# A change to a kernel

A Trainium2 kernel in raw Bass. Each change is traced through the code before it is run; then its result is given, and at the end why.

## The inputs

From the reference program:

~~~python
D_MODEL = 1024
BATCH = 1
SEQ = 512
DEPTH = 1
D_A = D_MODEL
K_A = 3
D_B = D_MODEL
K_B = 31
N_MEM = 256
N_HEADS = 4
HEAD_DIM = D_MODEL // N_HEADS
D_ATT = N_HEADS * HEAD_DIM
N_BRANCH = 3
D_FF = 2816
K_F = 3
EPS = 1e-6
IN_SPLITS = (3 * D_A, 3 * D_A + 2 * D_B, 3 * D_A + 2 * D_B + D_ATT)
D_IN = 3 * D_A + 2 * D_B + D_ATT + N_BRANCH * D_MODEL
N_MIXERS = 4
NEG = -1e30
BIG = 1e30
T5_BUCKETS = 32
T5_MAX_DIST = 128
ATTN_HEADS = 16
HEAD_DIM_2 = D_MODEL // ATTN_HEADS
KV_HEADS = 4
GQA = ATTN_HEADS // KV_HEADS
Q_BLOCK = 128
SWA_WINDOW = 128
RWKV_HEAD = 64
RWKV_HEADS = D_MODEL // RWKV_HEAD
RWKV_LORA_W = 64
RWKV_LORA_A = 64
RWKV_GN_EPS = 64e-5
NSA_CMP_LEN = 32
NSA_CMP_STRIDE = 16
NSA_CMP_HIDDEN = 128
NSA_SEL_LEN = 64
NSA_TOPK = 16
NSA_WINDOW = 512
NSA_SEL_QCHUNK = 64
LRU_WIDTH = 1280
LRU_BLOCKS = 16
LRU_BLOCK = LRU_WIDTH // LRU_BLOCKS
LRU_C = 8.0
CONV_WIDTH = 4
_drawn_inputs = setup_inputs
def setup_inputs(seed=0):
    out = dict(first_inputs(seed))
    for name, value in second_inputs(seed + 1).items():
        if name != "x":
            out[name + "_2"] = value
    return out
def setup_inputs(seed=0):
    import zlib
    import numpy as np
    out = dict(_drawn_inputs(seed))
    spreads = {}
    factors = {'norm_mix_g': 2.859,
     'norm_mem_g': 8.0,
     'b_gate': 8.0,
     'conv_b_bias': 4.177,
     'ln_b_g': 7.733,
     'ln_b_b': 8.0,
     'norm_ffn_g': 4.333,
     'norm_final_g': 2.913,
     'norm_g_2': 5.023,
     'a_sinks_2': 33.825}
    for name, (base, spread) in spreads.items():
        noise = np.random.default_rng([zlib.crc32(name.encode()), seed]).standard_normal(out[name].shape)
        drawn = base * np.exp(spread * noise) if base else spread * noise
        out[name] = __import__('jax').numpy.asarray(drawn.astype(out[name].dtype))
    for name, factor in factors.items():
        out[name] = (out[name] * factor).astype(out[name].dtype)
    return out
~~~

## The kernel

This version passes the check below. Parts that the changes do not touch are left out, as marked.

~~~python
from contextlib import ExitStack
import concourse.bass as bass
from concourse import mybir
F32 = mybir.dt.float32
F32R = mybir.dt.float32r
ALU = mybir.AluOpType
ACT = mybir.ActivationFunctionType
AX_X = mybir.AxisListType.X
P = 128
SEQ = 512
D = 1024
KT = D // P
MEM = 256
TAPS = 31
F_TILES = 22
HEADS_A, HEADS_B, KV_B = 4, 16, 4
WINDOW = 128
EPS = 1e-6
NEG = -1e30
UNIT = KT * P
SLOTS = 4
R_KV = 0
R_LONG = 4
R_Q = 8
R_SHORT = 10
R_MIX_A = 16
R_MIX_C = 20
R_MIX_B = 24
R_OUT = 28
R_UP = 30
R_DOWN = 41
R_QKV = 47
R_Z = 50
R_LAST = 52
ROUNDS = 54
DOWN_SKIPS = 4
X_TILES = (6, 7, 9, 10, 11, 13, 14, 15)
CONV_Q = 6
CONV_SHORT = 108
CONV_A = 5
CONV_ENDS = 3
LN_MEAN = 4
LN_CENTRE = {5: (0, 1), 6: (2, 3), 7: (4, 5), 8: (6, 7)}
LN_TOTAL = 9
LN_ROOT = 10
LN_TILES = {11: (0, 1), 12: (2, 3), 13: (4, 5), 14: (6, 7)}
Z_BANK = 3
PARAMS = {}
# ... lines 49 to 54 left out
N_PARAMS = _at
N_MEM, N_X, N_LN, N_FFN, N_FINAL, N_LAST = range(6)
def build(nc, weights, x, mem, params, consts, table, onehot, out):
    with ExitStack() as ctx:
        base = 16512
        top = [0]
        def sb(name, shape, dt, kb=None):
            n = 4
            for v in shape[1:]:
                n *= v
            if kb is None:
                at = TEMPS + top[0]
                top[0] += (n + 31) // 32 * 32
            else:
                at = int(kb * 1024)
            return nc.alloc_sbuf_tensor_at(name, shape, dt, offset=base + at)
        TEMPS = 185 * 1024
        def sem(name):
            return ctx.enter_context(nc.semaphore(name))
        raw = [sb(f"w_raw{s}", [P, UNIT], F32, 4 * s) for s in range(SLOTS)]
        w_high = sb("w_high", [P, SLOTS, UNIT], F32R, 16)
# ... lines 76 to 144 left out
        def col(name, j):
            return par[:, bass.ds(j + PARAMS[name], 1)]
        acc = ctx.enter_context(nc.psum_tensor("acc", [P, SLOTS, SEQ], F32))
        side = ctx.enter_context(nc.psum_tensor("side", [P, 4, SEQ], F32))
        strip_dram = nc.dram_tensor("strip_dram", [HEADS_B, 3 * P], F32, kind="Internal")
        rows_dram = nc.dram_tensor("rows_dram", [P, HEADS_B * 3 * P], F32, kind="Internal")
# ... lines 151 to 153 left out
        unit_done = sem("unit_done")
# ... lines 155 to 234 left out
        stored = sem("stored")
        def uses(m, s):
            if not isinstance(m, int) or m < R_QKV:
                return m
            if m < R_LAST:
                return m - DOWN_SKIPS
            return R_Z - DOWN_SKIPS + m - R_LAST + (KT if s == Z_BANK else 0)
        def at_least(eng, s, n):
            if not isinstance(n, int) or n > 0:
                eng.wait_ge(s, n)
        def older(step):
            return sum(1 for t in range(step) if t % 8 >= 2)
        GATE_EARLY = {10: 0, 11: 1, 12: 2, 13: 3}
        def take_window(act, it):
            p, n = it // 4, it % 4
            act.wait_ge(sw_pv, it + 1)
            act.activation(o2[:, 4 * p:4 * p + 4, n * P:(n + 1) * P],
                           acc[:, 2, :].rearrange("p (r c) -> p r c", r=4), ACT.Copy).then_inc(sw_out, 1)
        block = ctx.enter_context(nc.Block())
        @block.sync
        def _(sp):
            for i in range(2):
                sp.dma_start(mem_in[:, 4 * i:4 * i + 4, :], mem[:, 4 * i:4 * i + 4, :]).then_inc(mem_landed[i], 16)
            for s in range(SLOTS):
                sp.dma_start(raw[s][:, :], weights[s]).then_inc(landed[s], 16)
            for i in range(2):
                sp.dma_start(x_in[:, 4 * i:4 * i + 4, :], x[:, 4 * i:4 * i + 4, :]).then_inc(x_landed[i], 16)
            with sp.Fori(1, ROUNDS) as m:
                for s in range(SLOTS):
                    sp.wait_ge(weight_low, 4 * m + (s - 3))
                    sp.dma_start(raw[s][:, :], weights[4 * m + s]).then_inc(landed[s], 16)
            for j in range(KT):
                sp.wait_ge(result_ready, j + 1)
                sp.dma_start(out[:, j, :], result[:, j, :]).then_inc(stored, 16)
            sp.wait_ge(stored, 16 * KT)
        @block.gpsimd
        def _(pool):
            pool.memset(long_u[:, :, 0:1], 0.0).then_inc(pads_set, 1)
            pool.memset(conv_sum, 0.0).then_inc(pads_set, 1)
            pool.wait_ge(ln_low, KT)
            pool.dma_start(x1[:, :, :], x).then_inc(x_again, 16)
            pool.wait_ge(unit_done, 4 * R_DOWN)
            pool.dma_start(table_sb[:, :], table).then_inc(tables_landed, 16)
            pool.dma_start(onehot_sb[:, :], onehot[0:32, :]).then_inc(tables_landed, 16)
            pool.dma_start(neg_sb[:, :], onehot[32:48, :]).then_inc(tables_landed, 16)
            pool.wait_ge(strip_ready, 1)
            pool.dma_start(strip_dram[:, :], strip[:, :]).then_inc(strip_stored, 16)
            pool.wait_ge(strip_stored, 16)
            row = HEADS_B * 3 * P
            pool.dma_start(rows_dram[:, :], bass.AP(strip_dram, 0, [[0, P], [1, row]])).then_inc(strip_stored, 16)
            pool.wait_ge(strip_stored, 32)
            toeplitz = bass.AP(rows_dram, P - 1, [[row - 1, P], [3 * P, HEADS_B], [1, 2 * P]])
            pool.dma_start(bias[:, :, :], toeplitz).then_inc(bias_landed, 16)
            pool.wait_ge(bias_landed, 16)
        @block.scalar
        def _(act):
            def round_high(m, s):
                if isinstance(m, int) and m >= ROUNDS:
                    return
                act.wait_ge(landed[s], 16 * m + 16)
                at_least(act, unit_done, 4 * m + (s - 3))
                act.activation(w_high[:, s, :], raw[s][:, :], ACT.Copy).then_inc(weight_high, 1)
            def ahead(m, s):
                round_high(m + (s + 2) // 4, (s + 2) % 4)
            def squares(norm, k, src, width, *waits):
                n = KT * norm + k
                for w in waits:
                    act.wait_ge(*w)
                at_least(act, square_added, n - 1)
                act.activation(square[:, k % 2, 0:width], src, ACT.Square).then_inc(squared, 1)
            def root(norm, n=SEQ // P):
                act.wait_ge(recip_done, norm + 1)
                act.activation(root_col[:, 0:n], stat_col[:, 0:n], ACT.Sqrt).then_inc(root_done, 1)
            def high_tiles(first, high, width):
                for k in range(KT):
                    act.wait_ge(scaled, first + k + 1)
                    act.activation(high[:, k, :], part[:, k % 2, 0:width], ACT.Copy).then_inc(act_high, 1)
            def gate_of(m, half, bias_col=None):
                act.wait_ge(unit_done, 4 * m + (2 * half + 1))
                at_least(act, taken[2 * half + 1], m)
                act.activation(gate[:, half, :], acc[:, 2 * half, :], ACT.Sigmoid,
                               bias=0.0 if bias_col is None else bias_col).then_inc(taken[2 * half], 1)
            def x_high(k):
                act.wait_ge(scaled, KT + k + 1)
                act.activation(h_high[:, k, :], part[:, k % 2, :], ACT.Copy).then_inc(act_high, 1)
# ... lines 320 to 328 left out
            for m in range(R_KV, R_LONG):
                for s in range(SLOTS):
# ... lines 331 to 334 left out
                    if m < 2:
                        act.wait_ge(unit_done, 4 * m + s + 1)
                        act.activation(k_mem[:, 4 * m + s, :], acc[:, s, 0:MEM], ACT.Copy).then_inc(taken[s], 1)
                    elif s % 2 == 1:
                        act.wait_ge(unit_done, 4 * m + s + 1)
                        at = 4 * P * (m - 2) + 2 * P * (s // 2)
                        for t in range(2):
# ... lines 342 to 352 left out
            with act.Fori(R_Q, R_SHORT) as m:
                for s in range(SLOTS):
                    ahead(m, s)
                    act.wait_ge(unit_done, 4 * m + (s + 1))
                    act.activation(q[:, 4 * m + (s - 4 * R_Q), :], acc[:, s, :], ACT.Copy,
                                   scale=1.0 / 16).then_inc(taken[s], 1)
            def attend(head, stage):
                if stage == 1:
                    act.wait_ge(scores_done, head + 1)
                    act.wait_ge(row_max, head + 1)
                    for t in range(4):
                        act.activation(probs[:, t, :], side[:, t // 2, MEM * (t % 2):MEM * (t % 2) + MEM], ACT.Exp,
                                       bias=small[:, 0, t:t + 1], accum_out=small[:, 1, t:t + 1])\
                           .then_inc(exp_done, 1)
                if stage == 4:
                    act.wait_ge(probs_turned, head + 1)
                    at_least(act, pv_done, head)
                    act.activation(probs_t[:, 0, :], side[:, 2, :], ACT.Copy).then_inc(turned_act, 1)
                if stage == 0 and head:
                    head -= 1
                    act.wait_ge(pv_done, head + 1)
                    for d in range(2):
                        act.activation(o_high[:, 2 * head + d, :], side[:, d, :], ACT.Copy)\
                           .then_inc(o_high_done, 1)
            def short_body(i):
                for e in range(12):
                    m, s, tile, what = 3 * i + (R_SHORT + e // 4), e % 4, 4 * i + e // 3, e % 3
                    ahead(m, s)
                    attend(2 * i + e // 6, e % 6)
                    if what == 0:
                        act.wait_ge(unit_done, 4 * m + (s + 1))
                        at_least(act, short_step, 4 * tile - 3)
                        if tile == 0:
                            act.wait_ge(taken[1], R_SHORT)
                        act.activation(short_c, acc[:, s, :], ACT.Copy).then_inc(taken[s], 1)
                    if what == 2:
                        act.wait_ge(short_step, 4 * tile + 4)
                        act.activation(ya_high[:, tile, :], part[:, e // 3 % 2, :], ACT.Copy)\
                           .then_inc(short_high, 1)
            for i in range(2):
                short_body(i)
            attend(HEADS_A, 0)
            def mix_round(m, first, branch, extra=None):
                for s in range(SLOTS):
                    ahead(m, s)
                    if s % 2 == 1:
                        gate_of(m, s // 2, col("gate_b", 2 * m + (s // 2 - 2 * first + KT * branch)))
                    if extra:
                        extra(m, s)
            def merge_high(m, s):
                if s % 2 == 1:
                    j = 2 * m + (s // 2 - 2 * R_MIX_B)
                    act.wait_ge(merge_done, j + (KT + 1))
                    act.activation(m_high[:, j, :], merged[:, j, :], ACT.Copy).then_inc(merged_high, 1)
# ... lines 407 to 423 left out
            with act.Fori(R_MIX_B, R_OUT) as m:
                mix_round(m, R_MIX_B, 1, merge_high)
            def residual_round(m, first, norm, src):
                for s in range(SLOTS):
                    ahead(m, s)
                    n = 4 * m + (s - 4 * first)
                    act.wait_ge(taken[s], uses(first, s) + 1 + (m - first))
                    at_least(act, square_added, n + (KT * norm - 1))
                    act.activation(square[:, s % 2, :], src[:, n, :], ACT.Square).then_inc(squared, 1)
# ... lines 433 to 436 left out
            def up_round(m):
                for s in range(SLOTS):
                    ahead(m, s)
                    half = s // 2
                    j = 2 * m + (half - 2 * R_UP)
                    w = 3 * j + (3 * F_TILES * (s % 2) + 2)
                    act.wait_ge(unit_done, 4 * m + (s + 1))
                    at_least(act, ffn_mul, 2 * m + (half - 2 * R_UP - 1))
                    act.activation(ffn_y[s], acc[:, s, :], ACT.Copy, scale=col("ffn_w", w)).then_inc(ffn_first, 1)
                    if s % 2 == 1:
                        act.wait_ge(taken[s - 1], m + 1)
                        act.activation(ffn_y[s - 1], ffn_y[s - 1], ACT.Silu).then_inc(ffn_silu, 1)
                        act.wait_ge(ffn_mul, j + 1)
                        act.activation(f_high[:, j, :], part[:, half, :], ACT.Copy).then_inc(ffn_high, 1)
            up_round(R_UP)
            with act.Fori(R_UP + 1, R_DOWN) as m:
                up_round(m)
            def down_body(i):
                for e in range(12):
                    m, s, n = 3 * i + (R_DOWN + e // 4), e % 4, 4 * i + e // 3
                    ahead(m, s)
                    if e % 3 == 2:
                        act.wait_ge(taken[e // 3], i + (R_DOWN + 1))
                        at_least(act, square_added, n + (KT * N_FINAL - 1))
                        act.activation(square[:, e // 3 % 2, :], x2[:, n, :], ACT.Square).then_inc(squared, 1)
                        at_least(act, gained_added, n - 1)
                        act.activation(gate[:, e // 3 % 2, :], x2[:, n, :], ACT.Square, scale=col("g_final", n))\
                           .then_inc(gained_squared, 1)
# ... lines 465 to 470 left out
            for m in range(R_QKV, R_QKV + 2):
                for s in range(SLOTS):
                    ahead(m, s)
                    act.wait_ge(unit_done, 4 * m + s + 1)
                    act.activation(q2[:, 4 * (m - R_QKV) + s, :], acc[:, s, :], ACT.Copy, scale=1.0 / 8)\
                       .then_inc(taken[s], 1)
            m = R_QKV + 2
            for s in range(SLOTS):
                ahead(m, s)
                if s == 2:
                    continue
                act.wait_ge(unit_done, 4 * m + s + 1)
                if s < 2:
                    act.activation(k2[:, s, :], acc[:, s, :], ACT.Copy).then_inc(taken[s], 1)
                else:
                    for t in range(2):
                        act.activation(v2[:, 2 * t:2 * t + 2, :],
                                       acc[:, 2 + t, :].rearrange("p (a c) -> p a c", a=2), ACT.Copy)\
                           .then_inc(taken[2 + t], 1)
            def exps(step):
                lo = 0 if step % 8 >= 2 else P
                pr, sm = sw_probs[step % 3], sw_small[step % 3]
                act.wait_ge(sw_minus, step + 1)
                act.wait_ge(sw_step, 6 * step + 6)
                for r in range(4):
                    act.activation(pr[:, r, lo:], pr[:, r, lo:], ACT.Exp, bias=sm[:, 0, r:r + 1],
                                   accum_out=sm[:, 1, r:r + 1]).then_inc(sw_exp, 1)
                act.activation(sm[:, 2, :], sm[:, 2, :], ACT.Exp).then_inc(sw_exp, 1)
            def silus(tiles):
                for k in tiles:
                    act.activation(z[:, k, :], z[:, k, :], ACT.Silu).then_inc(z_silu, 1)
            for step in range(3):
                exps(step)
            for step in range(2 * KT):
                if step % 2 == 0:
                    ahead(R_Z + step // 8, step // 2 % 4)
                act.wait_ge(sw_turned, step + 1)
                at_least(act, sw_pv, (step - 3) // 2 + 1)
                act.activation(sw_probs_t[step % 3][:, 1, :], acc[:, 1, :], ACT.Copy).then_inc(sw_turned_act, 1)
                if step + 3 < 2 * KT:
                    exps(step + 3)
                if step % 2 == 1:
                    j = step // 2
                    act.wait_ge(unit_done, 4 * R_Z + j + 1)
                    act.activation(z[:, j, :], acc[:, Z_BANK, :], ACT.Copy).then_inc(taken[Z_BANK], 1)
                    act.wait_ge(taken[Z_BANK], uses(R_Z, 0) + j + 1)
                    if j:
                        take_window(act, j - 1)
                if step == min(GATE_EARLY) - 1:
                    silus(range(4))
                if step in GATE_EARLY:
                    k = GATE_EARLY[step]
                    act.wait_ge(gated, k + 1)
                    act.activation(o2_high[:, k, :], part[:, k % 2, :], ACT.Copy).then_inc(gated_high, 1)
            take_window(act, KT - 1)
            silus(range(4, KT))
            for k in range(4, KT):
                act.wait_ge(gated, k + 1)
                act.activation(o2_high[:, k, :], part[:, k % 2, :], ACT.Copy).then_inc(gated_high, 1)
            for m in range(R_LAST, ROUNDS):
                residual_round(m, R_LAST, N_LAST, x3)
            root(N_LAST)
        @block.tensor
        def _(pe):
            def product(m, s, moving, width=SEQ, blocks=range(KT), bank=None, first=True, last=True,
                        used=None, ready=None):
                bank = s if bank is None else bank
                pe.wait_ge(weight_low, 4 * m + (s + 1))
                if first:
                    at_least(pe, taken[bank], uses(m, bank) if used is None else used)
                for b, k in enumerate(blocks):
                    if ready:
                        pe.wait_ge(ready[0], ready[1] + k + 1)
                    for w, v in ((w_high, 0), (w_high, 1), (w_low, 0)):
                        mm = pe.matmul(acc[:, bank, 0:width], w[:, s, b * P:(b + 1) * P], moving[v][:, k, :],
                                       start=first and b == 0 and w is w_high and v == 0,
                                       stop=last and b == len(blocks) - 1 and w is w_low)
                mm.then_inc(unit_done, 1)
            def two(m, s, moving, ready, width=SEQ):
                for i in range(2):
                    pe.wait_ge(weight_low, 4 * m + (s + i + 1))
                    at_least(pe, taken[s + i], uses(m, s + i))
                for k in range(KT):
                    pe.wait_ge(ready[0], ready[1] + k + 1)
                    for i in range(2):
                        for w, v in ((w_high, 0), (w_high, 1), (w_low, 0)):
                            mm = pe.matmul(acc[:, s + i, 0:width], w[:, s + i, k * P:(k + 1) * P],
                                           moving[v][:, k, :], start=k == 0 and w is w_high and v == 0,
                                           stop=k == KT - 1 and w is w_low)
                        if k == KT - 1:
                            mm.then_inc(unit_done, 1)
            def rows(m, s, still, tiles):
                pe.wait_ge(weight_low, 4 * m + (s + 2))
                for i in range(2):
                    at_least(pe, taken[s + i], uses(m, s + i))
                half = tiles // 2
                for t in range(tiles):
                    at = 2 * P * (t % half)
                    for k in range(KT):
                        for v, w in ((0, w_high), (0, w_low), (1, w_high)):
                            mm = pe.matmul(acc[:, s + t // half, at:at + 2 * P], still[v][:, k, t * P:(t + 1) * P],
                                           w[:, s:s + 2, k * P:(k + 1) * P], start=k == 0 and v == 0 and w is w_high,
                                           stop=k == KT - 1 and v == 1)
                mm.then_inc(unit_done, 2)
            def total(norm, width):
                pe.wait_ge(square_added, KT * (norm + 1))
                for t in range(width // P):
                    mm = pe.matmul(side[:, 3, t:t + 1], sum_sq[:, t * P:(t + 1) * P], ones[:, 0:1],
                                   start=True, stop=True)
                mm.then_inc(stat_done, 1)
            def spread(norm, width):
                pe.wait_ge(root_done, norm + 1)
                for t in range(width // P):
                    mm = pe.matmul(side[:, 3, t * P:(t + 1) * P], root_col[:, t:t + 1].broadcast_to((P, P)), ident,
                                   start=True, stop=True)
                mm.then_inc(rstd_ready, 1)
            h = (h_high, h_low)
            memory = (mem_high, mem_low)
# ... lines 589 to 592 left out
            for s in range(2, SLOTS):
                product(0, s, memory, MEM)
            total(N_X, SEQ)
            for s in range(SLOTS):
                product(1, s, memory, MEM)
                if s == 1:
                    spread(N_X, SEQ)
# ... lines 600 to 603 left out
            for s in range(2, SLOTS):
                product(R_LONG, s, h)
            with pe.Fori(R_LONG + 1, R_SHORT) as m:
                for s in range(SLOTS):
                    product(m, s, h)
            def attend(head, stage):
                if stage == 0:
                    for s in range(SLOTS):
                        pe.wait_ge(taken[s], R_SHORT)
                    at_least(pe, o_low_done, 2 * head)
                    for t in range(4):
                        for d in range(2):
                            mm = pe.matmul(side[:, t // 2, MEM * (t % 2):MEM * (t % 2) + MEM],
                                           q[:, 2 * head + d, t * P:(t + 1) * P], k_mem[:, 2 * head + d, :],
                                           start=d == 0, stop=d == 1)
                    mm.then_inc(scores_done, 1)
                if stage == 3:
                    pe.wait_ge(probs_ready, 4 * head + 4)
                    at_least(pe, turned_act, head)
                    at_least(pe, turned_dve, head)
                    for t in range(4):
                        for b in range(2):
                            mm = pe.transpose(side[:, 2 + b, t * P:(t + 1) * P], probs[:, t, b * P:(b + 1) * P],
                                              ident)
                    mm.then_inc(probs_turned, 1)
                if stage == 5:
                    pe.wait_ge(turned_act, head + 1)
                    pe.wait_ge(turned_dve, head + 1)
                    for d in range(2):
                        for b in range(2):
                            mm = pe.matmul(side[:, d, :], v_mem[:, b, (2 * head + d) * P:(2 * head + d + 1) * P],
                                           probs_t[:, b, :], start=b == 0, stop=b == 1)
                    mm.then_inc(pv_done, 1)
            for i in range(2):
                for e in range(12):
                    m, s = 3 * i + R_SHORT + e // 4, e % 4
                    product(m, s, h)
                    attend(2 * i + e // 6, e % 6)
            pe.wait_ge(short_low, KT)
            def mix_round(m, moving):
                for s in range(SLOTS):
                    product(m, s, h if s % 2 == 0 else moving)
            with pe.Fori(R_MIX_A, R_MIX_C) as m:
                mix_round(m, (ya_high, ya_low))
            pe.wait_ge(o_low_done, KT)
            for m in range(R_MIX_C, R_MIX_B):
                for s in range(SLOTS):
                    product(m, s, h if s % 2 == 0 else (o_high, o_low))
                    i = 4 * (m - R_MIX_C) + s
                    if i == LN_MEAN:
                        pe.wait_ge(conv_step, 32 * KT)
                        pe.matmul(side[:, 2, :], ones, conv_sum, start=True, stop=True).then_inc(mean_done, 1)
                    if i == LN_TOTAL:
                        total(N_LN, SEQ)
                    if i == LN_ROOT:
                        spread(N_LN, SEQ)
            product(R_MIX_B, 0, h)
            product(R_MIX_B, 1, (yb_high, yb_low), ready=(ln_low, 0))
            product(R_MIX_B, 2, h)
            product(R_MIX_B, 3, (yb_high, yb_low))
            with pe.Fori(R_MIX_B + 1, R_OUT) as m:
                mix_round(m, (yb_high, yb_low))
            two(R_OUT, 0, (m_high, m_low), (merged_low, 0))
            for s in range(2, SLOTS):
                product(R_OUT, s, (m_high, m_low))
            for s in range(SLOTS):
                product(R_OUT + 1, s, (m_high, m_low))
            total(N_FFN, SEQ)
            spread(N_FFN, SEQ)
            two(R_UP, 0, h, (act_low, 2 * KT))
            for s in range(2, SLOTS):
                product(R_UP, s, h)
            with pe.Fori(R_UP + 1, R_DOWN) as m:
                for s in range(SLOTS):
                    product(m, s, h)
            def down_body(i):
                for e in range(12):
                    m, s = 3 * i + (R_DOWN + e // 4), e % 4
                    blocks = (range(0, 8), range(8, 15), range(15, 22))[e % 3]
                    if e < 3:
                        pe.wait_ge(ffn_low, blocks[-1] + 1)
                    product(m, s, (f_high, f_low), blocks=blocks, bank=e // 3, first=e % 3 == 0,
                            last=e % 3 == 2, used=i + R_DOWN)
            down_body(0)
            pe.wait_ge(tables_landed, 48)
            pe.matmul(side[0:HEADS_B, 2, 0:3 * P], table_sb[:, :], onehot_sb[:, :], start=True, stop=True)\
              .then_inc(strip_done, 1)
            down_body(1)
            total(N_FINAL, SEQ)
            pe.wait_ge(gained_added, KT)
            for t in range(SEQ // P):
                mm = pe.matmul(side[:, 2, t:t + 1], sum_gained[:, t * P:(t + 1) * P], ones[:, 0:1],
                               start=True, stop=True)
            mm.then_inc(gained_stat, 1)
            pe.wait_ge(root2_done, 1)
            for t in range(SEQ // P):
                mm = pe.matmul(side[:, 2, t * P:(t + 1) * P], root_col[:, 4 + t:5 + t].broadcast_to((P, P)), ident,
                               start=True, stop=True)
            mm.then_inc(rstd2_ready, 1)
            xn = (xn_high, xn_low)
            two(R_QKV, 0, xn, (act_low, 3 * KT))
            spread(N_FINAL, SEQ)
            for s in range(2, SLOTS):
                product(R_QKV, s, xn)
            for s in range(SLOTS):
                product(R_QKV + 1, s, xn)
            for s in range(2):
                product(R_QKV + 2, s, xn)
            rows(R_QKV + 2, 2, xn, 4)
            def window_of(step):
                g, n = 2 * (step // 8) + step % 2, step % 8 // 2
                return g, g // 2, 64 * (g % 2), n, (0, 1) if n else (1,)
            def scores(step):
                g, p, at, n, blocks = window_of(step)
                at_least(pe, sw_step, 6 * (step - 2) + 4)
                for r in range(4):
                    mm = pe.matmul(side[:, 2 * (step % 2) + r // 2, MEM * (r % 2) + P * blocks[0]:MEM * (r % 2) + MEM],
                                   q2[at:at + 64, 4 * p + r, n * P:(n + 1) * P],
                                   k2[at:at + 64, p, (n - 1 + blocks[0]) * P:(n + 1) * P], start=True, stop=True)
                mm.then_inc(sw_scores, 1)
            def turn(step):
                blocks = window_of(step)[4]
                pe.wait_ge(sw_ready, step + 1)
                at_least(pe, sw_turned_act, step)
                at_least(pe, sw_turned_dve, older(step))
                for b in blocks:
                    for r in range(4):
                        mm = pe.transpose(acc[:, b, r * P:(r + 1) * P], sw_probs[step % 3][:, r, b * P:(b + 1) * P],
                                          ident)
                mm.then_inc(sw_turned, 1)
            def outputs(it):
                step = 2 * it
                n, blocks = window_of(step)[3:]
                pe.wait_ge(sw_turned_act, step + 2)
                at_least(pe, sw_turned_dve, older(step + 2))
                at_least(pe, sw_out, it)
                for b in blocks:
                    for e in range(2):
                        g, _, at = window_of(step + e)[:3]
                        mm = pe.matmul(acc[at:at + 64, 2, :], v2[:, n - 1 + b, g * 64:(g + 1) * 64],
                                       sw_probs_t[(step + e) % 3][:, b, :], start=b == blocks[0], stop=b == 1)
                mm.then_inc(sw_pv, 1)
            for s in range(SLOTS):
                pe.wait_ge(taken[s], uses(R_Z, s))
            for step in range(3):
                scores(step)
            for step in range(2 * KT):
                turn(step)
                if step % 2 == 0:
                    j = step // 2
                    product(R_Z + j // 4, j % 4, xn, bank=Z_BANK, used=uses(R_Z, 0) + j)
                if step + 3 < 2 * KT:
                    scores(step + 3)
                if step % 2 == 1:
                    outputs(step // 2)
            pe.wait_ge(sw_out, KT)
            two(R_LAST, 0, (o2_high, o2_low), (gated_low, 0))
            for s in range(2, SLOTS):
                product(R_LAST, s, (o2_high, o2_low))
            for s in range(SLOTS):
                product(R_LAST + 1, s, (o2_high, o2_low))
            total(N_LAST, SEQ)
            spread(N_LAST, SEQ)
        @block.vector
        def _(dve):
            def take_low(m, s):
                if isinstance(m, int) and m >= ROUNDS:
                    return
                dve.wait_ge(weight_high, 4 * m + (s + 1))
                dve.tensor_tensor(w_low[:, s, :], raw[s][:, :], w_high[:, s, :].bitcast(F32), ALU.subtract)\
                   .then_inc(weight_low, 1)
            def ahead(m, s):
                take_low(m + (s + 2) // 4, (s + 2) % 4)
            def clear_sum(n):
                dve.memset(sum_sq[:, :], 0.0).then_inc(sum_cleared, 1)
            def add_square(norm, k, slot, width=SEQ):
                n = k + KT * norm
                dve.wait_ge(squared, n + 1)
                at_least(dve, square_added, n)
                dve.wait_ge(sum_cleared, norm + 1)
                dve.tensor_tensor(sum_sq[:, 0:width], sum_sq[:, 0:width], square[:, slot, 0:width], ALU.add)\
                   .then_inc(square_added, 1)
            def mean_square(norm, width):
                n = width // P
                dve.wait_ge(stat_done, norm + 1)
                dve.tensor_scalar(stat_col[:, 0:n], side[:, 3, 0:n], 1.0 / D, EPS, ALU.mult, ALU.add)\
                   .then_inc(stat_read, 1)
                dve.wait_ge(stat_read, norm + 1)
                dve.reciprocal(stat_col[:, 0:n], stat_col[:, 0:n]).then_inc(recip_done, 1)
                clear_sum(norm + 1)
            def scale_tile(first, k, src, gain, width):
                dve.scalar_tensor_tensor(part[:, k % 2, 0:width], src, col(gain, k), side[:, 3, 0:width],
                                         ALU.mult, ALU.mult).then_inc(scaled, 1)
            def low_tile(first, k, high, low, width):
                dve.wait_ge(act_high, first + k + 1)
                dve.tensor_tensor(low[:, k, :], part[:, k % 2, 0:width], high[:, k, :].bitcast(F32), ALU.subtract)\
                   .then_inc(act_low, 1)
            def scale_all(norm, first, src, gain, high, low, width):
                dve.wait_ge(rstd_ready, norm + 1)
                for k in range(KT):
                    at_least(dve, act_low, first + k - 1)
                    scale_tile(first, k, src[:, k, :], gain, width)
                    if k:
                        low_tile(first, k - 1, high, low, width)
                low_tile(first, KT - 1, high, low, width)
            taps = list(range(1, TAPS)) + [0]
            def conv(tile, ops):
# ... lines 811 to 838 left out
            for m in range(R_KV, R_LONG):
                for s in range(SLOTS):
                    ahead(m, s)
                    if m == 0:
                        add_square(N_X, 2 * s, 0)
                        add_square(N_X, 2 * s + 1, 1)
                    if m == 1 and s == 0:
                        mean_square(N_X, SEQ)
                    if 4 * m + s in X_TILES:
# ... lines 848 to 851 left out
            with dve.Fori(R_LONG, R_Q) as m:
                for s in range(SLOTS):
                    ahead(m, s)
                    if s % 2 == 1:
                        half = s // 2
                        dve.wait_ge(taken[s - 1], m + 1)
                        dve.wait_ge(unit_done, 4 * m + (s + 1))
                        dve.tensor_tensor(long_u[:, 2 * m + (half - 2 * R_LONG), 1:SEQ + 1], acc[:, s, :],
                                          gate[:, half, :], ALU.mult).then_inc(taken[s], 1)
            dve.wait_ge(pads_set, 2)
            for s in (1, 3):
                dve.wait_ge(taken[s], R_Q)
            steps = TAPS + 1
            def conv_by(n, at=[0]):
                while at[0] < n:
                    conv(at[0] // steps, [at[0] % steps])
                    at[0] += 1
            for m in range(R_Q, R_SHORT):
                for s in range(SLOTS):
                    ahead(m, s)
                    conv_by(CONV_Q * (4 * (m - R_Q) + s + 1))
            def attend(head, stage):
                if stage == 1:
                    dve.wait_ge(scores_done, head + 1)
                    dve.tensor_reduce(small[:, 0, :], side[:, 0:2, :].rearrange("p a (b c) -> p (a b) c", b=2),
                                      AX_X, ALU.max, negate=True).then_inc(row_max, 1)
                if stage == 2:
                    dve.wait_ge(exp_done, 4 * head + 4)
                    dve.reciprocal(small[:, 2, :], small[:, 1, :]).then_inc(recip_rows, 1)
                    dve.wait_ge(recip_rows, head + 1)
                    for t in range(4):
                        dve.tensor_scalar(probs[:, t, :], probs[:, t, :], small[:, 2, t:t + 1], None, ALU.mult)\
                           .then_inc(probs_ready, 1)
                if stage == 4:
                    dve.wait_ge(probs_turned, head + 1)
                    at_least(dve, pv_done, head)
                    dve.tensor_copy(probs_t[:, 1, :], side[:, 3, :]).then_inc(turned_dve, 1)
                if stage == 0 and head:
                    head -= 1
                    dve.wait_ge(pv_done, head + 1)
                    for d in range(2):
                        dve.wait_ge(o_high_done, 2 * head + (d + 1))
                        dve.tensor_tensor(o_low[:, 2 * head + d, :], side[:, d, :],
                                          o_high[:, 2 * head + d, :].bitcast(F32), ALU.subtract)\
                           .then_inc(o_low_done, 1)
            def short_body(i):
                for e in range(12):
                    m, s, t, what = 3 * i + (R_SHORT + e // 4), e % 4, e // 3, e % 3
                    tile = 4 * i + t
                    ahead(m, s)
                    attend(2 * i + e // 6, e % 6)
                    n = 4 * tile
                    if what == 1:
                        dve.wait_ge(taken[(s - 1) % 4], m + (1 if s else 0))
                        dve.wait_ge(unit_done, 4 * m + (s + 1))
                        at_least(dve, short_step, n)
                        dve.tensor_tensor(short_t, acc[:, s, :], short_c, ALU.mult).then_inc(short_step, 1)
                        dve.wait_ge(short_step, n + 1)
                        dve.tensor_scalar(short_y, short_t, col("short_w", 3 * tile + 2), None, ALU.mult)\
                           .then_inc(short_step, 1)
                        for shift in (1, 2):
                            dve.wait_ge(short_step, n + 1 + shift)
                            ins = dve.scalar_tensor_tensor(
                                square[:, 0, shift:SEQ], gate[:, 1, 0:SEQ - shift],
                                col("short_w", 3 * tile + (2 - shift)), square[:, 0, shift:SEQ], ALU.mult, ALU.add)
                            ins.then_inc(short_step if shift == 1 else taken[s], 1)
                    if what == 2:
                        dve.wait_ge(unit_done, 4 * m + (s + 1))
                        dve.wait_ge(taken[(s - 1) % 4], m + (1 if s else 0))
                        at_least(dve, short_low, tile - 1)
                        dve.tensor_tensor(part[:, t % 2, :], acc[:, s, :], short_y, ALU.mult).then_inc(short_step, 1)
                        dve.wait_ge(short_step, n + 4)
                        dve.memset(small[:, 5, 0:1], 0.0).then_inc(taken[s], 1)
                        dve.wait_ge(short_high, tile + 1)
                        dve.tensor_tensor(ya_low[:, tile, :], part[:, t % 2, :], ya_high[:, tile, :].bitcast(F32),
                                          ALU.subtract).then_inc(short_low, 1)
                    conv_by(8 * CONV_Q + (12 * i + e + 1) * CONV_SHORT // 24)
            for i in range(2):
                short_body(i)
            attend(HEADS_A, 0)
            def mix_round(m, first, kind, extra=None):
                for s in range(SLOTS):
                    ahead(m, s)
                    if s % 2 == 1:
                        half = s // 2
                        j = 2 * m + (half - 2 * first)
                        dve.wait_ge(taken[s - 1], m + 1)
                        dve.wait_ge(unit_done, 4 * m + (s + 1))
                        if kind == 0:
                            dve.tensor_tensor(merged[:, j, :], acc[:, s, :], gate[:, half, :], ALU.mult)\
                               .then_inc(taken[s], 1)
                        else:
                            dve.tensor_tensor(gate[:, half, :], acc[:, s, :], gate[:, half, :], ALU.mult)\
                               .then_inc(merge_part, 1)
                            dve.wait_ge(merge_part, j + (KT * (kind - 1) + 1))
                            dve.tensor_tensor(merged[:, j, :], merged[:, j, :], gate[:, half, :], ALU.add)\
                               .then_inc(merge_done, 1)
                            dve.wait_ge(merge_done, j + (KT * (kind - 1) + 1))
                            dve.memset(small[:, 5, 0:1], 0.0).then_inc(taken[s], 1)
                    if extra:
                        extra(m, s)
            def conv_part(m, s):
                conv_by(8 * CONV_Q + CONV_SHORT + CONV_A * (4 * (m - R_MIX_A) + s + 1))
            for m in range(R_MIX_A, R_MIX_C):
                mix_round(m, R_MIX_A, 0, conv_part)
            def ln_work(m, s):
                i = 4 * (m - R_MIX_C) + s
                if i <= CONV_ENDS:
                    rest = steps * KT - 8 * CONV_Q - CONV_SHORT - 16 * CONV_A
                    conv_by(steps * KT - rest * (CONV_ENDS - i) // (CONV_ENDS + 1))
                if i == LN_MEAN:
                    dve.wait_ge(mean_done, 1)
                    dve.tensor_scalar(mean, side[:, 2, :], 1.0 / D, None, ALU.mult).then_inc(mean_read, 1)
                    dve.wait_ge(mean_read, 1)
                if i in LN_CENTRE:
                    for k in LN_CENTRE[i]:
# ... lines 968 to 985 left out
            def merge_low(m, s):
                if s % 2 == 1:
                    j = 2 * m + (s // 2 - 2 * R_MIX_B)
                    dve.wait_ge(merged_high, j + 1)
                    dve.tensor_tensor(m_low[:, j, :], merged[:, j, :], m_high[:, j, :].bitcast(F32), ALU.subtract)\
                       .then_inc(merged_low, 1)
            with dve.Fori(R_MIX_B, R_OUT) as m:
                mix_round(m, R_MIX_B, 2, merge_low)
            dve.wait_ge(x_again, 16)
            def residual_round(m, first, norm, dst, src):
                for s in range(SLOTS):
                    ahead(m, s)
                    n = 4 * m + (s - 4 * first)
                    dve.wait_ge(unit_done, 4 * m + (s + 1))
                    dve.tensor_tensor(dst[:, n, :], acc[:, s, :], src[:, n, :], ALU.add).then_inc(taken[s], 1)
                    add_square(norm, n, s % 2)
            with dve.Fori(R_OUT, R_UP) as m:
# ... lines 1003 to 1005 left out
            def up_round(m):
                for s in range(SLOTS):
                    ahead(m, s)
                    half = s // 2
                    j = 2 * m + (half - 2 * R_UP)
                    w = 3 * j + 3 * F_TILES * (s % 2)
                    dve.wait_ge(ffn_first, 4 * m + (s + 1 - 4 * R_UP))
                    y = ffn_y[s]
                    dve.scalar_tensor_tensor(y[:, 1:SEQ], acc[:, s, 0:SEQ - 1], col("ffn_w", w + 1), y[:, 1:SEQ],
                                             ALU.mult, ALU.add).then_inc(ffn_step, 1)
                    dve.wait_ge(ffn_step, 4 * m + (s + 1 - 4 * R_UP))
                    dve.scalar_tensor_tensor(y[:, 2:SEQ], acc[:, s, 0:SEQ - 2], col("ffn_w", w), y[:, 2:SEQ],
                                             ALU.mult, ALU.add).then_inc(taken[s], 1)
                    if s % 2 == 1:
                        dve.wait_ge(taken[s], m + 1)
                        dve.wait_ge(ffn_silu, j + 1)
                        at_least(dve, ffn_low, j - 1)
                        dve.tensor_tensor(part[:, half, :], ffn_y[s - 1], y, ALU.mult).then_inc(ffn_mul, 1)
                        dve.wait_ge(ffn_high, j + 1)
                        dve.tensor_tensor(f_low[:, j, :], part[:, half, :], f_high[:, j, :].bitcast(F32),
                                          ALU.subtract).then_inc(ffn_low, 1)
            up_round(R_UP)
            with dve.Fori(R_UP + 1, R_DOWN) as m:
                up_round(m)
            def down_body(i):
                for e in range(12):
                    m, s, n = 3 * i + (R_DOWN + e // 4), e % 4, 4 * i + e // 3
                    ahead(m, s)
                    if e % 3 == 2:
                        dve.wait_ge(unit_done, 4 * m + (s + 1))
                        dve.tensor_tensor(x2[:, n, :], acc[:, e // 3, :], x1[:, n, :], ALU.add)\
                           .then_inc(taken[e // 3], 1)
# ... lines 1038 to 1085 left out
            def biased(step):
# ... lines 1087 to 1099 left out
                dve.wait_ge(sw_step, 6 * step + 5)
                dve.tensor_scalar(sm[:, 0, :], sm[:, 5, :], -1.0, None, ALU.mult).then_inc(sw_minus, 1)
                dve.tensor_tensor(sm[:, 2, :], sink, sm[:, 5, :], ALU.subtract).then_inc(sw_step, 1)
            def normalised(step):
                lo = 0 if step % 8 >= 2 else P
                pr, sm = sw_probs[step % 3], sw_small[step % 3]
                dve.wait_ge(sw_exp, 5 * step + 5)
                dve.tensor_tensor(sm[:, 4, :], sm[:, 1, :], sm[:, 2, :], ALU.add).then_inc(sw_sum, 1)
                dve.wait_ge(sw_sum, step + 1)
                dve.reciprocal(sm[:, 4, :], sm[:, 4, :]).then_inc(sw_recip, 1)
                dve.wait_ge(sw_recip, step + 1)
                dve.tensor_tensor(pr[:, :, lo:], pr[:, :, lo:],
                                  sm[:, 4, :].unsqueeze(2).broadcast_to((P, 4, 2 * P - lo)), ALU.mult)\
                   .then_inc(sw_ready, 1)
            def gate_tile(k):
                dve.wait_ge(z_silu, k + 1)
                dve.wait_ge(sw_out, 4 * (k // 4) + 4)
                at_least(dve, gated_low, k - 1)
                dve.tensor_tensor(part[:, k % 2, :], o2[:, k, :], z[:, k, :], ALU.mult).then_inc(gated, 1)
            def gated_low_of(k):
                dve.wait_ge(gated_high, k + 1)
                dve.tensor_tensor(o2_low[:, k, :], part[:, k % 2, :], o2_high[:, k, :].bitcast(F32), ALU.subtract)\
                   .then_inc(gated_low, 1)
# ... lines 1123 to 1126 left out
            for step in range(2 * KT):
                if step % 2 == 0:
                    ahead(R_Z + step // 8, step // 2 % 4)
                if step % 8 >= 2:
                    dve.wait_ge(sw_turned, step + 1)
                    at_least(dve, sw_pv, (step - 3) // 2 + 1)
                    dve.tensor_copy(sw_probs_t[step % 3][:, 0, :], acc[:, 0, :]).then_inc(sw_turned_dve, 1)
                if step + 1 < 2 * KT:
                    normalised(step + 1)
# ... lines 1136 to 1166 left out
def kernel(**inputs):
# ... lines 1168 to 1171 left out
    def units(w):
        n = w.shape[1] // P
        return w.reshape(KT, P, n, P).transpose(2, 1, 0, 3).reshape(n, P, UNIT)
    def pairs(u, v):
        return np.stack([u, v], 1).reshape(-1, P, UNIT)
# ... lines 1177 to 1197 left out
    def channels(t):
        return np.ascontiguousarray(t.reshape(-1, KT, P).transpose(2, 1, 0))
    def cols(t):
        t = np.atleast_2d(t)
        return t.reshape(t.shape[0], -1, P).transpose(2, 1, 0).reshape(P, -1)
# ... lines 1203 to 1218 left out
    args = [nc.dram_tensor(n, v.shape, mybir.dt.from_np(v.dtype), kind="ExternalInput").ap()
            for n, v in arrays.items()]
    out = nc.dram_tensor("out", (P, KT, SEQ), F32, kind="ExternalOutput").ap()
# ... lines 1222 to 1226 left out
~~~

## The check

Each version is built for the chip and then run in the instruction-level simulator with its race detector on. The run must end, and the outputs must be finite and agree with the reference within bounds. A version can fail by a data race, a semaphore race, a deadlock, NaN or inf, wrong values, a read of memory that it has not written, or a refusal by the build. The simulator fills memory that was never written with NaN and refuses most reads of bytes that still belong to an earlier tile.

## Change 1, to the kernel above

~~~diff
--- before.py
+++ after.py
@@ -507,6 +507,8 @@
                 act.wait_ge(sw_turned, step + 1)
                 at_least(act, sw_pv, (step - 3) // 2 + 1)
                 act.activation(sw_probs_t[step % 3][:, 1, :], acc[:, 1, :], ACT.Copy).then_inc(sw_turned_act, 1)
+                if step % 2 == 0 and step:
+                    take_window(act, step // 2 - 1)
                 if step + 3 < 2 * KT:
                     exps(step + 3)
                 if step % 2 == 1:
@@ -514,8 +516,6 @@
                     act.wait_ge(unit_done, 4 * R_Z + j + 1)
                     act.activation(z[:, j, :], acc[:, Z_BANK, :], ACT.Copy).then_inc(taken[Z_BANK], 1)
                     act.wait_ge(taken[Z_BANK], uses(R_Z, 0) + j + 1)
-                    if j:
-                        take_window(act, j - 1)
                 if step == min(GATE_EARLY) - 1:
                     silus(range(4))
                 if step in GATE_EARLY:
@@ -749,11 +749,11 @@
                 scores(step)
             for step in range(2 * KT):
                 turn(step)
-                if step % 2 == 0:
-                    j = step // 2
-                    product(R_Z + j // 4, j % 4, xn, bank=Z_BANK, used=uses(R_Z, 0) + j)
                 if step + 3 < 2 * KT:
                     scores(step + 3)
+                j, half = step // 2, step % 2
+                product(R_Z + j // 4, j % 4, xn, blocks=range(4 * half, 4 * half + 4), bank=Z_BANK,
+                        first=half == 0, last=half == 1, used=uses(R_Z, 0) + j)
                 if step % 2 == 1:
                     outputs(step // 2)
             pe.wait_ge(sw_out, KT)
@@ -900,6 +900,7 @@
                     tile = 4 * i + t
                     ahead(m, s)
                     attend(2 * i + e // 6, e % 6)
+                    conv_by(8 * CONV_Q + (12 * i + e + 1) * CONV_SHORT // 24)
                     n = 4 * tile
                     if what == 1:
                         dve.wait_ge(taken[(s - 1) % 4], m + (1 if s else 0))
@@ -925,7 +926,6 @@
                         dve.wait_ge(short_high, tile + 1)
                         dve.tensor_tensor(ya_low[:, tile, :], part[:, t % 2, :], ya_high[:, tile, :].bitcast(F32),
                                           ALU.subtract).then_inc(short_low, 1)
-                    conv_by(8 * CONV_Q + (12 * i + e + 1) * CONV_SHORT // 24)
             for i in range(2):
                 short_body(i)
             attend(HEADS_A, 0)
~~~

### Trace

1. The hunks, in order.
- ACT: `take_window(act, step // 2 - 1)` moves from the odd steps to the even steps above 0. It touches `acc` bank 2, `o2`, `sw_pv`, `sw_out`.
- ACT: the old `if j:` call after the z copy goes.
- PE: `scores(step + 3)` now precedes `product`. The Z product is split into two calls of four blocks on bank 3, touching `unit_done`, `taken[3]`, `w_high`, `w_low`, `xn`.
- DVE: in `short_body`, `conv_by(...)` moves from the end of an `e` trip to just after `attend`.

2. `take_window`: the old trips were steps 3, 5, ..., 15 for it = 0..6; the new ones are steps 2, 4, ..., 14 for the same values, with it = 7 still after the loop. Can step 2 stall? It waits `sw_pv >= 1`, from `outputs(0)` at PE step 1. That needs `sw_turned_act >= 2`, which ACT raised at steps 0 and 1, and `older(2) = 0`. Middle: step 8 takes it = 3, waiting `sw_pv >= 4` from PE step 7, whose `sw_turned_act >= 8` ACT has raised. Last: step 14, `sw_pv >= 7` from PE step 13. Bank 2 is rewritten only after `at_least(pe, sw_out, it)`. `gate_tile(0)` needs `sw_out >= 4`, now reached at ACT step 8, before its use at step 10. This closes.

3. `scores` first: `scores(3)` at PE step 0 waits `sw_step >= 6*1 + 4 = 10`, made by work on step 1, whose scores were issued before the loop. It writes `side`; the product writes `acc` bank 3. At step 4, `scores(7)` waits `sw_step >= 34`, work on step 5, already scored at step 2. The printed lines give no cycle, although part of `biased` is left out.

4. The split's operands: step 0 has blocks 0..3, `first=True`, `last=False`; step 1 has blocks 4..7, `first=False`, `last=True`. `start` occurs once and `stop` once, so accumulation in bank 3 continues. Which weight columns go with k = 4..7? The code takes `w[:, s, b * P:(b + 1) * P]` with b from `enumerate(blocks)`, so b = 0..3 again. Columns 0..511 multiply `moving[v][:, 4..7, :]`, and columns 512..1023 are never used. `units` lays a unit out as KT input blocks side by side, so z is finite and wrong. The same repeats for all eight tiles; z feeds `part = o2 * z`, hence the result.

5. The split's semaphore: each call ends in `mm.then_inc(unit_done, 1)`, so each Z tile now gives two increments. Before step 0 the count is 4*R_Z = 200 under the code's own numbering. (`R_DOWN` units keep one increment each, so that numbering holds.) PE step 0 makes 201, step 1 makes 202, step 2 makes 203; step 15 makes 216 instead of 208.

6. ACT at step 1, j = 0, waits `unit_done >= 4 * R_Z + j + 1`, which is 201, then reads `acc[:, Z_BANK, :]`. The value 201 comes from the first half only. Does an earlier ACT wait order the second half? `sw_turned >= 2` comes from `turn(1)`, issued before that half. `sw_pv` needs (1-3)//2+1 = 0, so no wait. `exps(4)` waits on `sw_minus` and `sw_step`, which follow `scores(4)`, also now issued before the second half. `outputs(0)` comes after it, but ACT first waits for that at step 2. So nothing printed orders the second half's twelve matmuls into bank 3 against ACT's read of bank 3.

7. The Trainium skill's PSUM page states that a TensorE write and a ScalarE read of one bank and quadrant together is a collision, and that bank access needs a semaphore guard. At j = 1 the wait is 202, already met by tile 0's second half, so ACT step 3 is equally unguarded against step 3's half. At j = 7 the wait of 208 was passed long before.

8. Other readers of `unit_done`: all later thresholds are met too early, by up to 8. In `residual_round` DVE waits 4*52 + 1 = 209 for the first R_LAST unit, while the count reaches 216 before that unit starts, so DVE may read bank 0 before or during `two(R_LAST, 0, ...)`. Counts only exceed thresholds, so this brings no hang.

9. `conv_by` move: its target count is unchanged and only its place on the DVE queue shifts. Does it touch `square`, `gate` or `part`? The body of `conv` is left out, so nothing is drawn from it.

10. Weighing: two faults are certain in the code. The unordered access to bank 3 is met at ACT step 1, while the loop runs, by the race detector. The wrong weight blocks would show only when outputs are compared. The forecast is a data race on PSUM bank 3, with wrong values behind it.

Verdict before the run: it fails with a data race (chance of passing: 2 in 100).

### Result

The version failed with a data race.

~~~text
PsumBankConflict: PSUM bank conflict (core 0): Activation READ(acc) and the earlier PE WRITE(acc) both use PSUM bank 3, partitions 0-31, and nothing orders them: the earlier instruction is PE instruction #4978 and engine Activation is only synchronized with PE instructions through #4966.
Prior Instruction I-5350 :  PE Matmult out=[dt.float32@acc_set+1536:[[2048, 128], [1, 512]]] in=[dt.float32r@xn_high_80_set+3584:[[4096, 128], [1, 512]], dt.float32r@w_low_54_set+384:[[4096, 128], [1, 128]]] start_tensor_calc=False stop_tensor_calc=True tile_size=(128, 128) tile_position=(0, 0)  update:S[unit_done]++1
Current Instruction I-1433 : ACT Activation wait:S[unit_done]>=201 out=[dt.float32@z_85_set:[[4096, 128], [1, 512]]] in=[dt.float32@acc_set+1536:[[2048, 128], [1, 512]], 0, 1, 0] func=ActivationFunctionType.Copy  update:S[result_taken3]++1
~~~

## Trying a fix

Steps 5 and 6 found it: Activation's wait `unit_done>=201` is met at PE #4966, while bank 3's half runs through #4978, twelve matmuls later. The message also bears out step 4: `xn_high_80_set+3584` is block 7, `w_low_54_set+384` block 3. Both need repair.

~~~diff
--- before.py
+++ after.py
@@ -534,5 +534,5 @@
         def _(pe):
             def product(m, s, moving, width=SEQ, blocks=range(KT), bank=None, first=True, last=True,
-                        used=None, ready=None):
+                        used=None, ready=None, skip=0, done=True):
                 bank = s if bank is None else bank
                 pe.wait_ge(weight_low, 4 * m + (s + 1))
@@ -543,8 +543,9 @@
                         pe.wait_ge(ready[0], ready[1] + k + 1)
                     for w, v in ((w_high, 0), (w_high, 1), (w_low, 0)):
-                        mm = pe.matmul(acc[:, bank, 0:width], w[:, s, b * P:(b + 1) * P], moving[v][:, k, :],
+                        mm = pe.matmul(acc[:, bank, 0:width], w[:, s, (skip + b) * P:(skip + b + 1) * P], moving[v][:, k, :],
                                        start=first and b == 0 and w is w_high and v == 0,
                                        stop=last and b == len(blocks) - 1 and w is w_low)
-                mm.then_inc(unit_done, 1)
+                if done:
+                    mm.then_inc(unit_done, 1)
             def two(m, s, moving, ready, width=SEQ):
                 for i in range(2):
@@ -754,5 +755,5 @@
                 j, half = step // 2, step % 2
                 product(R_Z + j // 4, j % 4, xn, blocks=range(4 * half, 4 * half + 4), bank=Z_BANK,
-                        first=half == 0, last=half == 1, used=uses(R_Z, 0) + j)
+                        first=half == 0, last=half == 1, used=uses(R_Z, 0) + j, skip=4 * half, done=half == 1)
                 if step % 2 == 1:
                     outputs(step // 2)
~~~

Only the second half now raises `unit_done`, so 201 follows all of tile 0 and the total returns to 208. `skip` pairs weight columns 4..7 with `xn` blocks 4..7, while `down_body` keeps its defaults. Completion moves to odd PE steps, but `ahead` at ACT step 2j needs only 199 + j, met at PE step 2j - 3, so no cycle appears. The remaining risk is the moved `conv_by`, which calls `conv`, whose body is left out. Chance of passing: 91 in 100.

The patched version passed the check.

The run confirms that counting once per Z tile and pairing weight columns with input blocks passes; it was not run on a chip. One reading in the try is false: "met at PE #4966". The first half meets the wait; four transposes of `turn(1)` and four matmuls of `scores(4)` follow, and #4966 fits the last of those. The patch cures the faults, gives up no part of the change, and tests no hunk alone.

## Why change 1 failed

The code's rule is one count per finished unit. Before the change one call held all 24 matmuls of a Z tile, so its count protected ACT's copy. The second rule: a block's weight columns must follow its place in the unit.

On a chip the result would be wrong too: the PSUM page says overlapping access to one bank and quadrant raises an error and mostly gives colliding readers wrong data, and the wrong weight blocks spoil z anyway (not run).

The trace in hindsight. Steps 5 and 6 decided it and hold: the wait is met by the first half, and the message's gap is step 6's twelve matmuls. Step 4's claim is borne out as to operands; the wrong z itself was not run. Step 8's early thresholds, 216 against 209, were not run; the patched version returns the count to 208 after step 15. Step 9 drew nothing from the left-out `conv`, and step 3 noted that part of `biased` is left out. The patched version keeps the moves of steps 2, 3 and 9, and the check met no fault there.

To carry over. When a helper that signals completion is called in parts, recount its semaphore against every absolute threshold, and check that slice indices taken from `enumerate` still start at the right block.
